# Moving the per-layer vector, spatial and decay loads from the GpSimd queue to the sync queue, with their semaphores rebased to the layer stride

A Trainium2 kernel in raw Bass, reviewed for correctness before it was run.

## The reference

~~~python
import jax
import jax.numpy as jnp
from jax import lax
import numpy as np
D_MODEL = 1024
BATCH = 1
SEQ = 512
DEPTH = 2
EPS = 1e-6
NEG_INF = -1e30
RET_HEADS = 4
RET_DK = 128
RET_DV = 128
RET_CHUNK = 128
RET_ROPE_BASE = 10000.0
SG_GROUPS = 4
SG_DIM = 128
SG_CHUNK = 128
DIL_PAIRS = ((128, 1), (512, 4), (2048, 16))
DIL_HEADS = 4
DIL_HD = 128
DIL_BLOCK = 128
N_DIL = 3
RET_KW = RET_HEADS * RET_DK
RET_W = RET_HEADS * RET_DV
SG_W = SG_GROUPS * SG_DIM
DIL_W = DIL_HEADS * DIL_HD
BRANCH_W = 512
N_BRANCH = 3
D_FF = ((8 * D_MODEL + 3 * 256 - 1) // (3 * 256)) * 256
IN_SPLITS = (RET_KW, RET_KW, RET_W, RET_W, SG_W, SG_W,
             N_DIL * DIL_W, N_DIL * DIL_W, N_DIL * DIL_W, N_BRANCH * D_MODEL)
N_IN = 10752
kernel_name = "hybrid_retention_gmlp_dilated_attention_trunk"
def rms_norm(x, g):
    xf = x.astype(jnp.float32)
    y = xf * lax.rsqrt(jnp.mean(xf * xf, axis=-1, keepdims=True) + EPS)
    return (y * g.astype(jnp.float32)).astype(x.dtype)
def rms_normalize(x):
    xf = x.astype(jnp.float32)
    return xf * lax.rsqrt(jnp.mean(xf * xf, axis=-1, keepdims=True) + EPS)
def layer_norm(x, g, b):
    xf = x.astype(jnp.float32)
    mu = jnp.mean(xf, axis=-1, keepdims=True)
    xc = xf - mu
    var = jnp.mean(xc * xc, axis=-1, keepdims=True)
    return (xc * lax.rsqrt(var + EPS) * g.astype(jnp.float32) + b.astype(jnp.float32)).astype(x.dtype)
def split_cols(z):
    idx, acc = [], 0
    for n in IN_SPLITS[:-1]:
        acc += n
        idx.append(acc)
    return jnp.split(z, idx, axis=-1)
def rotary(x, pos):
    half = x.shape[-1] // 2
    inv = 1.0 / (RET_ROPE_BASE ** (jnp.arange(half, dtype=jnp.float32) / half))
    ang = pos.astype(jnp.float32)[:, None] * inv[None, :]
    cos = jnp.cos(ang)[None, :, None, :]
    sin = jnp.sin(ang)[None, :, None, :]
    xf = x.astype(jnp.float32)
    x1, x2 = xf[..., :half], xf[..., half:]
    return jnp.concatenate([x1 * cos - x2 * sin, x1 * sin + x2 * cos], axis=-1)
def retention(q, k, v):
    B, S, H, dk = q.shape
    dv = v.shape[-1]
    C = RET_CHUNK
    nc = S // C
    log_g = jnp.log1p(-(2.0 ** (-5.0 - jnp.arange(H, dtype=jnp.float32))))
    qc = q.reshape(B, nc, C, H, dk)
    kc = k.reshape(B, nc, C, H, dk) * (dk ** -0.5)
    vc = v.astype(jnp.float32).reshape(B, nc, C, H, dv)
    n = jnp.arange(C, dtype=jnp.float32)
    diff = n[:, None] - n[None, :]
    decay_in = jnp.where(diff >= 0, jnp.exp(log_g[:, None, None] * jnp.maximum(diff, 0.0)), 0.0)
    scores = jnp.einsum('bcnhd,bcmhd->bchnm', qc, kc) * decay_in
    inner = jnp.einsum('bchnm,bcmhe->bcnhe', scores, vc)
    zeta = jnp.exp(log_g[:, None] * (C - 1.0 - n)[None, :])
    chunk_kv = jnp.einsum('bcmhd,hm,bcmhe->bchde', kc, zeta, vc)
    g_chunk = jnp.exp(log_g * C)
    def step(R, s):
        return R * g_chunk[None, :, None, None] + s, R
    R0 = jnp.zeros((B, H, dk, dv), jnp.float32)
    _, R_prev = lax.scan(step, R0, jnp.moveaxis(chunk_kv, 1, 0))
    R_prev = jnp.moveaxis(R_prev, 0, 1)
    xi = jnp.exp(log_g[:, None] * (n + 1.0)[None, :])
    cross = jnp.einsum('bcnhd,bchde,hn->bcnhe', qc, R_prev, xi)
    return (inner + cross).reshape(B, S, H, dv)
def spatial_gating(u, v, ln_g, ln_b, w_s, b_s):
    B, S, _ = v.shape
    nc = S // SG_CHUNK
    v = layer_norm(v, ln_g, ln_b)
    vg = v.reshape(B, nc, SG_CHUNK, SG_GROUPS, SG_DIM)
    mask = jnp.tril(jnp.ones((SG_CHUNK, SG_CHUNK), dtype=bool))
    ws = jnp.where(mask[None], w_s, jnp.zeros_like(w_s))
    mixed = jnp.einsum('gnm,bcmgd->bcngd', ws, vg) + b_s.T[None, None, :, :, None]
    return u * mixed.reshape(B, S, SG_W)
def dilated_window_attention(q, k, v, window, dilation):
    B, S, H, hd = q.shape
    d = dilation
    n_back = window // d
    nprev = -(-n_back // DIL_BLOCK)
    span = d * DIL_BLOCK
    Lp = -(-S // span) * span
    L = Lp // d
    nb = L // DIL_BLOCK
    N = B * d
    def to_sub(t):
        t = jnp.pad(t.astype(jnp.float32), ((0, 0), (0, Lp - S), (0, 0), (0, 0)))
        t = t.reshape(B, L, d, H, hd).transpose(0, 2, 1, 3, 4)
        return t.reshape(N, nb, DIL_BLOCK, H, hd)
    qb, kb, vb = to_sub(q), to_sub(k), to_sub(v)
    def band(t):
        tp = jnp.pad(t, ((0, 0), (nprev, 0), (0, 0), (0, 0), (0, 0)))
        return jnp.concatenate([tp[:, j:j + nb] for j in range(nprev + 1)], axis=2)
    kw, vw = band(kb), band(vb)
    KW = (nprev + 1) * DIL_BLOCK
    i = jnp.arange(DIL_BLOCK)[:, None]
    j = jnp.arange(KW)[None, :]
    dist = i + nprev * DIL_BLOCK - j
    blk = jnp.arange(nb)[:, None, None]
    kpos = (blk - nprev) * DIL_BLOCK + j[None]
    valid = (dist >= 0)[None] & (dist <= n_back)[None] & (kpos >= 0)
    s = jnp.einsum('nbqhd,nbkhd->nbhqk', qb, kw) * (hd ** -0.5)
    s = jnp.where(valid[None, :, None], s, NEG_INF)
    m = jnp.max(s, axis=-1, keepdims=True)
    e = jnp.exp(s - m)
    den = jnp.sum(e, axis=-1, keepdims=True)
    lse = jnp.swapaxes((m + jnp.log(den))[..., 0], 2, 3)
    o = jnp.einsum('nbhqk,nbkhd->nbqhd', e, vw) / jnp.swapaxes(den[..., 0], 2, 3)[..., None]
    def from_sub(t):
        rest = t.shape[3:]
        t = t.reshape((B, d, L) + rest)
        t = jnp.moveaxis(t, 1, 2).reshape((B, Lp) + rest)
        return t[:, :S]
    return from_sub(o), from_sub(lse)
def setup_inputs(seed: int = 0) -> dict:
    key = jax.random.key(seed)
    ks = jax.random.split(key, 16)
    f32 = jnp.float32
    nrm = lambda k, shape: jax.random.normal(k, shape, f32)
    x = nrm(ks[0], (BATCH, SEQ, D_MODEL))
    g_mix = 1.0 + 0.02 * nrm(ks[1], (DEPTH, D_MODEL))
    w_in = nrm(ks[2], (DEPTH, D_MODEL, N_IN)) * D_MODEL ** -0.5
    ret_norm_g = 1.0 + 0.02 * nrm(ks[3], (DEPTH, RET_W))
    sg_ln_g = 1.0 + 0.02 * nrm(ks[4], (DEPTH, SG_W))
    sg_ln_b = 0.02 * nrm(ks[5], (DEPTH, SG_W))
    sg_w = nrm(ks[6], (DEPTH, SG_GROUPS, SG_CHUNK, SG_CHUNK)) * SG_CHUNK ** -0.5
    sg_b = 1.0 + 0.02 * nrm(ks[7], (DEPTH, SG_GROUPS, SG_CHUNK))
    dil_q_norm_g = 1.0 + 0.02 * nrm(ks[8], (DEPTH, DIL_HD))
    dil_k_norm_g = 1.0 + 0.02 * nrm(ks[9], (DEPTH, DIL_HD))
    w_branch = nrm(ks[10], (DEPTH, N_BRANCH, BRANCH_W, D_MODEL)) * BRANCH_W ** -0.5
    w_o = nrm(ks[11], (DEPTH, D_MODEL, D_MODEL)) * D_MODEL ** -0.5
    g_ffn = 1.0 + 0.02 * nrm(ks[12], (DEPTH, D_MODEL))
    w_gate_up = nrm(ks[13], (DEPTH, D_MODEL, 2 * D_FF)) * D_MODEL ** -0.5
    w_down = nrm(ks[14], (DEPTH, D_FF, D_MODEL)) * D_FF ** -0.5
    return {"x": x, "g_mix": g_mix, "w_in": w_in, "ret_norm_g": ret_norm_g,
            "sg_ln_g": sg_ln_g, "sg_ln_b": sg_ln_b, "sg_w": sg_w, "sg_b": sg_b,
            "dil_q_norm_g": dil_q_norm_g, "dil_k_norm_g": dil_k_norm_g,
            "w_branch": w_branch, "w_o": w_o, "g_ffn": g_ffn,
            "w_gate_up": w_gate_up, "w_down": w_down}
def reference(x, g_mix, w_in, ret_norm_g, sg_ln_g, sg_ln_b, sg_w, sg_b,
              dil_q_norm_g, dil_k_norm_g, w_branch, w_o, g_ffn, w_gate_up, w_down):
    B, S, D = x.shape
    pos = jnp.arange(S, dtype=jnp.int32)
    for l in range(DEPTH):
        h = rms_norm(x, g_mix[l])
        z = h @ w_in[l]
        qa, ka, va, ga, ub, vb, qc, kc, vc, gates = split_cols(z)
        qa = rotary(qa.reshape(B, S, RET_HEADS, RET_DK), pos)
        ka = rotary(ka.reshape(B, S, RET_HEADS, RET_DK), pos)
        ya = retention(qa, ka, va.reshape(B, S, RET_HEADS, RET_DV))
        ya = rms_normalize(ya) * ret_norm_g[l].reshape(RET_HEADS, RET_DV).astype(jnp.float32)
        ya = (jax.nn.silu(ga.astype(jnp.float32)) * ya.reshape(B, S, RET_W)).astype(x.dtype)
        yb = spatial_gating(jax.nn.gelu(ub), jax.nn.gelu(vb), sg_ln_g[l], sg_ln_b[l], sg_w[l], sg_b[l])
        qc = rms_normalize(qc.reshape(B, S, N_DIL, DIL_HEADS, DIL_HD)) * dil_q_norm_g[l].astype(jnp.float32)
        kc = rms_normalize(kc.reshape(B, S, N_DIL, DIL_HEADS, DIL_HD)) * dil_k_norm_g[l].astype(jnp.float32)
        vc = vc.reshape(B, S, N_DIL, DIL_HEADS, DIL_HD)
        outs, lses = [], []
        for gi, (win, dil) in enumerate(DIL_PAIRS):
            o, lse = dilated_window_attention(qc[:, :, gi], kc[:, :, gi], vc[:, :, gi], win, dil)
            outs.append(o)
            lses.append(lse)
        wts = jax.nn.softmax(jnp.stack(lses, axis=0), axis=0)
        yc = jnp.sum(wts[..., None] * jnp.stack(outs, axis=0), axis=0)
        yc = yc.reshape(B, S, DIL_W).astype(x.dtype)
        gt = jax.nn.sigmoid(gates.reshape(B, S, N_BRANCH, D).astype(jnp.float32)).astype(x.dtype)
        merged = (gt[:, :, 0] * (ya @ w_branch[l, 0])
                  + gt[:, :, 1] * (yb @ w_branch[l, 1])
                  + gt[:, :, 2] * (yc @ w_branch[l, 2]))
        x = x + merged @ w_o[l]
        h = rms_norm(x, g_ffn[l])
        gate, up = jnp.split(h @ w_gate_up[l], 2, axis=-1)
        x = x + (jax.nn.silu(gate) * up) @ w_down[l]
    return x
_drawn_inputs = setup_inputs
def setup_inputs(seed=0):
    import zlib
    import numpy as np
    out = dict(_drawn_inputs(seed))
    spreads = {}
    factors = {'ret_norm_g': 6.644,
     'sg_ln_g': 8.0,
     'sg_ln_b': 7.469,
     'sg_b': 5.884,
     'dil_q_norm_g': 8.0,
     'dil_k_norm_g': 8.0,
     'g_ffn': 2.948}
    for name, (base, spread) in spreads.items():
        noise = np.random.default_rng([zlib.crc32(name.encode()), seed]).standard_normal(out[name].shape)
        drawn = base * np.exp(spread * noise) if base else spread * noise
        out[name] = jnp.asarray(drawn.astype(out[name].dtype))
    for name, factor in factors.items():
        out[name] = (out[name] * factor).astype(out[name].dtype)
    return out
~~~

## The kernel before

This version passed the check below.

Parts that the change does not touch are left out, as marked.

~~~python
from contextlib import ExitStack
import numpy as np
import concourse.bass as bass
from concourse import mybir
P = 128
D_MODEL = 1024
SEQ = 512
DEPTH = 2
EPS = 1e-6
HEADS = 4
N_GROUP = 3
D_FF = 2816
KT = D_MODEL // P
BLK = SEQ // P
FF_HALF = D_FF // P // 2
DILATIONS = ((128, 1), (512, 4), (2048, 16))
ROPE_BASE = 10000.0
NEG = -1e30
SCALE = float(P) ** -0.5
RAW_SLOTS = 3
PART_SLOTS = 3
ALU = mybir.AluOpType
ACT = mybir.ActivationFunctionType
AX_X = mybir.AxisListType.X
# ... lines 25 to 48 left out
TILES = tiles_of_layer()
AT = {t: i for i, t in enumerate(TILES)}
# ... lines 51 to 58 left out
BLOCKS, SLABS = blocks_of_tiles()
STRIDE = 16 * SLABS
FIRST_USE = {s: min(i for i, b in enumerate(BLOCKS) if any(x[0] == s for x in b)) for s in range(SLABS)}
LAST_BLOCK = {b[0]: (i, b) for i, bs in enumerate(BLOCKS) for b in bs}
PROJECTION_EVENTS = []
for _i, _bs in enumerate(BLOCKS):
    PROJECTION_EVENTS += [("slab", b[0]) for b in _bs[:-1] if LAST_BLOCK[b[0]] == (_i, b)] + [(_i,)]
EVAC_BY_SCALAR = {"v", "rv", "sv", "rg", "su", "gate", "fgate"}
def score_chunks(b):
    return [(0, max(b - 1, 0), min(b, 1) + 1), (1, 0, b + 1), (2, 0, b + 1)]
SBLK = [sum(c[2] for c in score_chunks(b)) for b in range(BLK)]
SOFF = [sum(SBLK[:b]) for b in range(BLK)]
# ... lines 71 to 132 left out
STEPS = schedule()
# ... lines 134 to 145 left out
T_USERS = []
# ... lines 147 to 151 left out
S_USERS = []
# ... lines 153 to 157 left out
SQ_KEYS = keys("square")
STAT_GROUPS = keys("rstd")
PROD_KEYS = [s[1:] for s in STEPS if s[0] == "high" and s[1] != "yc"]
GATE_TILES = [i for i, t in enumerate(TILES) if t[0] in ("gate", "fgate")]
def build(nc, x_in, weights, vecs, spatial, rows, rotation, decay, masks, ident_in, out):
    with ExitStack() as ctx:
        def sb(name, shape, dt=F32):
            return ctx.enter_context(nc.sbuf_tensor(name, shape, dt))
        def signal(name, events):
            return Signal(ctx.enter_context(nc.semaphore(name)), events)
# ... lines 168 to 211 left out
        ret_q, ret_k, ret_g, ret_y = work[:, 3, :], work[:, 4, :], work[:, 5, :], work[:, 8, :]
        merged = [work[:, 9 + n, :] for n in range(KT)]
        gates = [work[:, 17 + n, :] for n in range(2)]
        sg_u = [work[:, n, :] for n in range(HEADS)]
        sg_v = work[:, 4:8, :]
        RS_OFF = [m * SEQ - P * m * (m - 1) // 2 for m in range(BLK)]
        psum = [ctx.enter_context(nc.psum_tensor(f"bank{i}", [P, SEQ], F32)) for i in range(8)]
        main_bank, score_bank, turn_bank = psum[0:2], psum[2:4], psum[4:6]
        out_bank, stat_bank = psum[6], psum[7]
        raw_loaded = [signal(f"raw_loaded{r}", [(s, i) for s in range(r, SLABS, RAW_SLOTS) for i in range(16)])
                      for r in range(RAW_SLOTS)]
        part_high_w = signal("weight_high_ready", keys("split"))
        part_low_w = signal("weight_low_ready", keys("split"))
        tile_done = signal("slab_used_tile_done", PROJECTION_EVENTS)
        slab_used = Signal(tile_done.sem, PROJECTION_EVENTS)
        for i, bs in enumerate(BLOCKS):
            for s in {b[0] for b in bs}:
                if LAST_BLOCK[s] == (i, bs[-1]):
# ... lines 230 to 238 left out
        bcast_done = signal("bcast_done", keys("bcast"))
        product = signal("product_ready", PROD_KEYS)
        high_ready = signal("high_ready", keys("high"))
        low_ready = signal("low_ready", keys("low"))
# ... lines 243 to 245 left out
        scored = signal("scored", [u for u in S_USERS])
        score_taken = signal("score_taken", [u for u in S_USERS])
        max_ready = signal("max_ready", keys("scores"))
        exp_ready = signal("exp_ready", keys("softmax"))
# ... lines 250 to 258 left out
        vector_chain = ctx.enter_context(nc.semaphore("vector_chain"))
        layer_input = ctx.enter_context(nc.semaphore("layer_input"))
        const_loaded = ctx.enter_context(nc.semaphore("const_loaded"))
        consts_set = ctx.enter_context(nc.semaphore("consts_set"))
        vec_loaded = ctx.enter_context(nc.semaphore("vec_loaded"))
        spatial_loaded = ctx.enter_context(nc.semaphore("spatial_loaded"))
        decay_loaded = [ctx.enter_context(nc.semaphore(f"decay_loaded{i}")) for i in range(2)]
        wait_carried = ctx.enter_context(nc.semaphore("wait_carried"))
        out_stored = ctx.enter_context(nc.semaphore("out_stored"))
        PRE_CONST = 16 * 4
        def layer_base(eng, layer):
            base = eng.snap(layer * STRIDE)
            eng.get_value_cache().nocache = True
            return base
        def own_wait(eng):
            eng.sem_inc(wait_carried, 1)
        def tile_stored(i):
            return stored_s if TILES[i][0] in EVAC_BY_SCALAR else stored_v
        def wait_tile_stored(eng, base, i):
            eng.wait_ge(tile_stored(i).sem, tile_stored(i).at(base, i))
        def wait_turn_bank(pe, base, n):
# ... lines 280 to 286 left out
            elif u[1] == "n":
                pe.wait_ge(product.sem, product.at(base, "h", u[2], KT - 1))
            elif u[1] == "k":
                pe.wait_ge(k_scaled.sem, k_scaled.at(base, *u[2:]))
            else:
                pe.wait_ge(product.sem, product.at(base, "yr", u[2]))
        def fill_up(eng, sig):
            eng.sem_inc(sig.sem, STRIDE - sig.count)
        def close(eng, base, sigs):
            for sig in sigs:
                eng.wait_ge(sig.sem, base + sig.count)
                fill_up(eng, sig)
        def parts(key):
            kind = key[0]
            if kind == "h":
                return h_high[:, key[2], :], h_low[:, key[2], :]
            n = {"yc": 0, "ys": 0, "yr": 4, "m": 4, "f": 0}[kind] + key[-1]
            return in_high[:, n, :], in_low[:, n, :]
        def input_tile(i, k):
            t = TILES[i]
            key = {"proj": lambda: ({2: "yc", 0: "yr", 1: "ys"}[t[1]], k),
                   "wo": lambda: ("m", k), "down": lambda: ("f", t[1], k)}.get(
                t[0], lambda: ("h", 1 if t[0] in ("fgate", "fup") else 0, k))()
            return key, parts(key)
        block = ctx.enter_context(nc.Block())
        @block.sync
        def _(sp):
            sp.dma_start(xT[:, :, :], x_in).then_inc(const_loaded, 16)
            def load(base, s, row_of):
                slot = s % RAW_SLOTS
                sp.dma_start(raw[:, slot, :, :].rearrange("p a n -> p (a n)"),
                             weights[bass.ds(row_of, 1)].rearrange("a p n -> (a p) n")).then_inc(
                    raw_loaded[slot].sem, 16)
            for s in range(RAW_SLOTS):
                load(0, s, s)
            sp.dma_start(rot[:, :, :], rotation).then_inc(const_loaded, 16)
            sp.dma_start(mask[:, :, :], masks).then_inc(const_loaded, 16)
            sp.dma_start(ident[:, :], ident_in).then_inc(const_loaded, 16)
            with sp.Fori(0, DEPTH) as layer:
                base = layer_base(sp, layer)
                for s in range(RAW_SLOTS, SLABS + RAW_SLOTS):
                    slot = (s if s < SLABS else s - SLABS) % RAW_SLOTS
                    before = s - RAW_SLOTS if s < SLABS else max(u for u in range(SLABS) if u % RAW_SLOTS == slot)
                    sp.wait_ge(part_low_w.sem, part_low_w.at(base, before))
                    if s >= SLABS:
                        fill_up(sp, raw_loaded[slot])
                    load(base, slot if s >= SLABS else s, layer * SLABS + s)
            for s in range(RAW_SLOTS):
                sp.wait_ge(raw_loaded[s].sem, DEPTH * STRIDE + 16)
            sp.wait_ge(layer_input, DEPTH * STRIDE + 1)
            sp.dma_start(out, xT[:, :, :]).then_inc(out_stored, 16)
            sp.wait_ge(out_stored, 16)
        @block.gpsimd
        def _(pool):
            def load_vecs(layer):
                pool.dma_start(vec[:, :], vecs[bass.ds(layer, 1)].rearrange("a p n -> (a p) n")).then_inc(
                    vec_loaded, 16)
            def load_spatial(layer):
                pool.dma_start(sgw[:, :, :], spatial[bass.ds(layer, 1)].rearrange("a p g n -> (a p) g n")).then_inc(
                    spatial_loaded, 16)
                pool.dma_start(row[:, :, :].rearrange("p r n -> p (r n)"),
                               rows[bass.ds(layer, 1)].rearrange("a r n -> (a r n)").partition_broadcast(P)).then_inc(
                    spatial_loaded, 16)
            load_vecs(0)
            load_spatial(0)
            with pool.Fori(0, DEPTH) as layer:
                base = layer_base(pool, layer)
                pool.wait_ge(layer_input, base + 1)
                for h in range(HEADS):
                    if h >= 2:
                        pool.wait_ge(score_taken.sem, score_taken.at(base, "rscore", h - 2, BLK - 1))
                    own_wait(pool)
                    pool.dma_start(decay_sb[:, h % 2, :], decay[h]).then_inc(decay_loaded[h % 2], 16)
                pool.wait_ge(score_taken.sem, score_taken.at(base, "mix", HEADS - 1))
                own_wait(pool)
                load_spatial(layer + 1)
                pool.wait_ge(product.sem, product.at(base, "h", 1, KT - 1))
                own_wait(pool)
                load_vecs(layer + 1)
            pool.wait_ge(vec_loaded, DEPTH * 16 + 16)
            pool.wait_ge(spatial_loaded, DEPTH * 32 + 32)
        @block.tensor
        def _(pe):
            pe.wait_ge(const_loaded, PRE_CONST)
            pe.wait_ge(consts_set, 2)
            def matmul(o, w, m, start, stop):
                return pe.matmul(o, w, m, start=start, stop=stop)
            def main(base, i):
                o = main_bank[i % 2]
                if i >= 2:
                    wait_tile_stored(pe, base, i - 2)
                blocks = BLOCKS[i]
                for n, (s, place, k) in enumerate(blocks):
                    if FIRST_USE[s] == i and (n == 0 or blocks[n - 1][0] != s):
                        pe.wait_ge(part_low_w.sem, part_low_w.at(base, s))
                    key, (hi, lo) = input_tile(i, k)
                    if key not in seen_inputs:
                        seen_inputs.add(key)
                        pe.wait_ge(low_ready.sem, low_ready.at(base, *key))
                    wh, wl = w_high[:, s % PART_SLOTS, place, :], w_low[:, s % PART_SLOTS, place, :]
                    matmul(o[:, :], wh, hi, n == 0, False)
                    matmul(o[:, :], wh, lo, False, False)
                    last = matmul(o[:, :], wl, hi, False, n == len(blocks) - 1)
                    if LAST_BLOCK[s] == (i, (s, place, k)) and n < len(blocks) - 1:
                        last.then_inc(slab_used.sem, 1)
                last.then_inc(tile_done.sem, 1)
            def stat(base, key):
                group = key[:2]
# ... lines 395 to 408 left out
            def score_target(base, user):
                n = S_USERS.index(user)
                if n >= 2:
                    pe.wait_ge(score_taken.sem, score_taken.at(base, *S_USERS[n - 2]))
                return score_bank[n % 2]
            seen_inputs = set()
            with pe.Fori(0, DEPTH * STRIDE, STRIDE) as base:
                pe.get_value_cache().nocache = True
                for kind, *key in STEPS:
# ... lines 418 to 427 left out
                    elif kind == "vtrans":
                        o = turn(base, (kind,) + key)
                        pe.wait_ge(stored_s.sem, stored_s.at(base, AT[key]))
                        for b in range(BLK):
                            last = pe.transpose(o[:, b * P:(b + 1) * P], vT[:, b * P:(b + 1) * P], ident[:, :])
# ... lines 433 to 449 left out
                    elif kind == "pv":
# ... lines 451 to 462 left out
                        last.then_inc(pv_done.sem, 1)
                    elif kind == "rscore":
                        h, m = key
                        o = score_target(base, ("rscore", h, m))
                        pe.wait_ge(stored_v.sem, stored_v.at(base, AT["rk", h]))
                        matmul(o[:, 0:SEQ - m * P], ret_k[:, m * P:(m + 1) * P], ret_q[:, m * P:SEQ],
                               True, True).then_inc(scored.sem, 1)
                    elif kind == "rpv":
                        h, = key
                        if h == 0:
                            pe.wait_ge(low_ready.sem, low_ready.at(base, "yc", HEADS - 1))
                        else:
                            pe.wait_ge(ret_copied.sem, ret_copied.at(base, h - 1))
                        pe.wait_ge(v_stored.sem, v_stored.at(base, "rv", h))
                        for m in range(BLK):
                            pe.wait_ge(score_taken.sem, score_taken.at(base, "rscore", h, m))
                            last = matmul(out_bank[:, m * P:SEQ], ret_v[:, m, :], ret_s[:, RS_OFF[m]:RS_OFF[m] + SEQ - m * P],
                                          m == 0, m == BLK - 1)
# ... lines 481 to 492 left out
        def _(act):
            act.wait_ge(const_loaded, PRE_CONST)
            act.wait_ge(consts_set, 2)
            with act.Fori(0, DEPTH * STRIDE, STRIDE) as base:
                act.get_value_cache().nocache = True
                act.wait_ge(layer_input, base + 1)
                for kind, *key in STEPS:
                    key = tuple(key)
                    if kind == "split":
                        s, = key
                        act.wait_ge(raw_loaded[s % RAW_SLOTS].sem, base + 16 * (s // RAW_SLOTS + 1))
                        if s >= PART_SLOTS:
                            act.wait_ge(slab_used.sem, slab_used.at(base, "slab", s - PART_SLOTS))
                        act.activation(w_high[:, s % PART_SLOTS, :, :], raw[:, s % RAW_SLOTS, :, :], ACT.Copy).then_inc(
                            part_high_w.sem, 1)
                    elif kind == "evac":
# ... lines 509 to 514 left out
                        if t[0] in ("v", "rv", "sv"):
# ... lines 516 to 519 left out
                            dst, func = vT[:, :], ACT.Gelu_apprx_tanh if t[0] == "sv" else ACT.Copy
                        elif t[0] == "rg":
                            if t[1] > 0:
                                act.wait_ge(product.sem, product.at(base, "yr", t[1] - 1))
                            dst, func = ret_g, ACT.Silu
                        elif t[0] == "su":
                            dst, func = sg_u[t[1]], ACT.Gelu_apprx_tanh
                        else:
                            n = GATE_TILES.index(i)
                            dst, func = gates[n % 2], ACT.Sigmoid if t[0] == "gate" else ACT.Silu
                            if n >= 2:
                                u = TILES[GATE_TILES[n - 2]]
                                j = AT["proj" if u[0] == "gate" else "fup", u[1], u[2]]
                                act.wait_ge(stored_v.sem, stored_v.at(base, j))
                        act.activation(dst, src, func).then_inc(stored_s.sem, 1)
                    elif kind == "square":
# ... lines 536 to 538 left out
                        if key[0] == "n":
                            src = xT[:, key[2], :]
                            if key[1] == 1:
                                act.wait_ge(stored_v.sem, stored_v.at(base, AT["wo", key[2]]))
                        elif key[0] == "c":
                            src = qk[key[2]]
                            act.wait_ge(stored_v.sem, stored_v.at(base, AT["q", key[1], 0] + key[2]))
                        else:
                            src = ret_y[:, :]
# ... lines 548 to 562 left out
                    elif kind == "high":
# ... lines 564 to 566 left out
                        else:
                            act.wait_ge(product.sem, product.at(base, *key))
                            src = prod[:, PROD_KEYS.index(key) % 2, :]
                        act.activation(parts(key)[0], src, ACT.Copy).then_inc(high_ready.sem, 1)
# ... lines 571 to 599 left out
                    elif kind == "ocopy":
                        h, = key
                        act.wait_ge(ret_done.sem, ret_done.at(base, h))
                        if h > 0:
                            act.wait_ge(product.sem, product.at(base, "yr", h - 1))
                        act.activation(ret_y[:, :], out_bank[:, :], ACT.Copy).then_inc(ret_copied.sem, 1)
                    elif kind == "ln":
                        act.wait_ge(ln_var.sem, ln_var.at(base))
                        act.activation(lnstd[:, :], mv[:, :, 1], ACT.Sqrt, bias=eps[:, 0:1]).then_inc(ln_std.sem, 1)
                close(act, base, [part_high_w, stored_s, squared, std_ready, high_ready, v_stored, exp_ready,
                                  probsT_stored, ret_copied, ln_std])
        @block.vector
        def _(dve):
            dve.memset(ones[:, :], 1.0).then_inc(consts_set, 1)
            dve.memset(eps[:, :], EPS).then_inc(consts_set, 1)
            dve.wait_ge(const_loaded, PRE_CONST)
            dve.wait_ge(consts_set, 2)
            dve.sem_inc(layer_input, 1)
            with dve.Fori(0, DEPTH * STRIDE, STRIDE) as base:
                dve.get_value_cache().nocache = True
                chained = [0]
                def chain(ins):
                    ins.then_inc(vector_chain, 1)
                    chained[0] += 1
                    dve.wait_ge(vector_chain, base + chained[0])
                def product_slot(key):
                    n = PROD_KEYS.index(key)
                    if n >= 2:
                        dve.wait_ge(low_ready.sem, low_ready.at(base, *PROD_KEYS[n - 2]))
                    return prod[:, n % 2, :]
                tmp_read = []
                def tmp_free():
                    if tmp_read:
                        sig, key = tmp_read[-1]
                        dve.wait_ge(sig.sem, sig.at(base, *key))
                dve.wait_ge(vec_loaded, base // STRIDE * 16 + 16)
                chain(dve.tensor_tensor(gqk[:, :], vec[:, 20:21], vec[:, 21:22], ALU.mult))
                for kind, *key in STEPS:
                    key = tuple(key)
                    if kind == "split":
                        s, = key
                        dve.wait_ge(part_high_w.sem, part_high_w.at(base, s))
                        dve.tensor_tensor(w_low[:, s % PART_SLOTS, :, :], raw[:, s % RAW_SLOTS, :, :],
                                          w_high[:, s % PART_SLOTS, :, :], ALU.subtract).then_inc(part_low_w.sem, 1)
                    elif kind == "evac":
                        i, = key
                        t = TILES[i]
                        if t[0] in EVAC_BY_SCALAR:
                            continue
                        dve.wait_ge(tile_done.sem, tile_done.at(base, i))
                        src = main_bank[i % 2][:, :]
                        if t[0] in ("q", "k"):
                            dve.tensor_copy(qk[t[2] + (3 if t[0] == "k" else 0)], src).then_inc(stored_v.sem, 1)
                        elif t[0] in ("rq", "rk"):
                            dst = ret_q if t[0] == "rq" else ret_k
                            half = P // 2
                            tmp_free()
                            dve.tensor_tensor(dst, src, rot[:, 0, :], ALU.mult)
                            dve.tensor_tensor(tmp[0:half, :], main_bank[i % 2][half:P, :], rot[half:P, 1, :], ALU.mult)
                            chain(dve.tensor_tensor(tmp[half:P, :], main_bank[i % 2][0:half, :], rot[0:half, 1, :], ALU.mult))
                            dve.tensor_tensor(dst, dst, tmp[:, :], ALU.add).then_inc(stored_v.sem, 1)
                            tmp_read.append((stored_v, (i,)))
                        elif t[0] == "proj":
                            _, br, n = t
                            dve.wait_ge(stored_s.sem, stored_s.at(base, AT["gate", br, n]))
                            g = gates[GATE_TILES.index(AT["gate", br, n]) % 2]
                            if br == 2:
                                dve.tensor_tensor(merged[n], src, g, ALU.mult).then_inc(stored_v.sem, 1)
                            else:
# ... lines 669 to 673 left out
                                else:
                                    dst = product_slot(("m", n))
                                    chain(dve.tensor_tensor(dst, merged[n], tmp[:, :], ALU.add))
                                    dve.sem_inc(product.sem, 1)
                                    dve.sem_inc(stored_v.sem, 1)
                        elif t[0] in ("wo", "down"):
                            dve.tensor_tensor(xT[:, t[-1], :], src, xT[:, t[-1], :], ALU.add).then_inc(stored_v.sem, 1)
                        else:
                            g = AT["fgate", t[1], t[2]]
                            dve.wait_ge(stored_s.sem, stored_s.at(base, g))
                            dst = product_slot(("f", t[1], t[2]))
                            chain(dve.tensor_tensor(dst, src, gates[GATE_TILES.index(g) % 2], ALU.mult))
                            dve.sem_inc(product.sem, 1)
                            dve.sem_inc(stored_v.sem, 1)
                    elif kind == "low":
                        dve.wait_ge(high_ready.sem, high_ready.at(base, *key))
# ... lines 690 to 692 left out
                    elif kind == "rstd":
                        cols = 24 if key[0] == "c" else BLK
                        if key[0] == "n":
                            dve.wait_ge(stat_done.sem, stat_done.at(base, "n", key[1], KT - 1))
                            dve.tensor_reduce(nsum[:, :], stat_bank[:, 0:4 * KT].rearrange("p (n b) -> p b n", b=BLK),
                                              AX_X, ALU.add).then_inc(norm_summed.sem, 1)
                        dve.wait_ge(std_ready.sem, std_ready.at(base, *key))
# ... lines 700 to 717 left out
                    elif kind == "hprod":
                        w, n = key
                        dve.wait_ge(bcast_done.sem, bcast_done.at(base, "n", w))
                        dst = product_slot(("h", w, n))
                        dve.scalar_tensor_tensor(dst, xT[:, n, :], vec[:, 8 * w + n:8 * w + n + 1],
                                                 turn_bank[T_USERS.index(("bcast", "n", w)) % 2][:, :],
                                                 ALU.mult, ALU.mult).then_inc(product.sem, 1)
                    elif kind == "kscale":
                        h, g = key
# ... lines 727 to 731 left out
                    elif kind == "scores":
                        h, b = key
                        at, m = SOFF[b] * P, (1 if b == 0 else 0)
                        for c, (g, _, n) in enumerate(score_chunks(b)):
                            m = (2 - n) if g == 0 else 2 + 4 * (g - 1) + 4 - n
                            dve.wait_ge(scored.sem, scored.at(base, "scores", h, b, c))
                            own_wait(dve)
                            dve.tensor_tensor_reduce(probs[:, at:at + n * P],
                                                     score_bank[S_USERS.index(("scores", h, b, c)) % 2][:, 0:n * P],
                                                     mask[:, m:m + n, :].rearrange("p a n -> p (a n)"), 1.0, -3e38,
                                                     ALU.add, ALU.max, smax[:, b, g:g + 1]).then_inc(score_taken.sem, 1)
                            at += n * P
                        dve.wait_ge(score_taken.sem, score_taken.at(base, "scores", h, b, 2))
                        chain(dve.tensor_tensor(smax2[:, b, :], smax[:, b, :], crow[:, :, b], ALU.mult))
                        dve.tensor_reduce(negm[:, b:b + 1], smax2[:, b, :], AX_X, ALU.max, negate=True).then_inc(
                            max_ready.sem, 1)
                    elif kind == "softmax":
                        h, b = key
                        dve.wait_ge(exp_ready.sem, exp_ready.at(base, h, b))
                        chain(dve.tensor_reduce(dsum[:, b:b + 1], den[:, b, :], AX_X, ALU.add))
                        chain(dve.reciprocal(rden[:, b:b + 1], dsum[:, b:b + 1]))
                        p = probs[:, SOFF[b] * P:(SOFF[b] + SBLK[b]) * P]
                        dve.tensor_scalar(p, p, rden[:, b:b + 1], None, ALU.mult).then_inc(probs_ready.sem, 1)
                    elif kind == "rscore":
                        h, m = key
                        n = SEQ - m * P
                        dve.wait_ge(scored.sem, scored.at(base, "rscore", h, m))
                        dve.wait_ge(decay_loaded[h % 2], base // STRIDE * 32 + 16 * (h // 2 + 1))
                        dve.tensor_tensor(ret_s[:, RS_OFF[m]:RS_OFF[m] + n],
                                          score_bank[S_USERS.index(("rscore", h, m)) % 2][:, 0:n],
                                          decay_sb[:, h % 2, 0:n], ALU.mult).then_inc(score_taken.sem, 1)
                    elif kind == "rscale":
                        h, = key
                        dve.wait_ge(bcast_done.sem, bcast_done.at(base, "r", h))
                        dve.wait_ge(squared.sem, squared.at(base, "r", h))
                        dve.wait_ge(stored_s.sem, stored_s.at(base, AT["rg", h]))
                        dst = product_slot(("yr", h))
                        tmp_free()
                        tmp_read.append((product, ("yr", h)))
                        chain(dve.scalar_tensor_tensor(tmp[:, :], ret_y[:, :], vec[:, 16 + h:17 + h],
                                                       turn_bank[T_USERS.index(("bcast", "r", h)) % 2][:, :],
                                                       ALU.mult, ALU.mult))
                        dve.tensor_tensor(dst, tmp[:, :], ret_g, ALU.mult).then_inc(product.sem, 1)
                    elif kind == "ln":
                        dve.wait_ge(spatial_loaded, base // STRIDE * 32 + 32)
                        chain(dve.tensor_tensor(sgw[:, :, :], sgw[:, :, :],
                                                mask[:, 10:11, :].broadcast_to([P, HEADS, P]), ALU.mult))
                        for c in range(HEADS):
                            dve.wait_ge(v_stored.sem, v_stored.at(base, "sv", c))
                        for b in range(BLK):
                            last = dve.bn_stats(bn6[:, b, :], sg_v[:, b, :])
                        chain(last)
                        own_wait(dve)
                        for b in range(BLK):
                            last = dve.bn_aggr(mv[:, b, :], bn6[:, b, :])
                        last.then_inc(ln_var.sem, 1)
                        dve.wait_ge(ln_std.sem, ln_std.at(base))
                        chain(dve.reciprocal(lnrs[:, :], lnstd[:, :]))
                        for b in range(BLK):
                            last = dve.tensor_scalar(sg_v[:, b, :], sg_v[:, b, :], mv[:, b, 0:1], lnrs[:, b:b + 1],
                                                     ALU.subtract, ALU.mult)
                        chain(last)
                        chain(dve.tensor_tensor(sg_v, sg_v, row[:, 0:1, :].broadcast_to([P, BLK, SEQ]), ALU.mult))
                        dve.tensor_tensor(sg_v, sg_v, row[:, 1:2, :].broadcast_to([P, BLK, SEQ]), ALU.add).then_inc(
                            ln_done.sem, 1)
                    elif kind == "mix":
                        g, = key
                        dve.wait_ge(scored.sem, scored.at(base, "mix", g))
                        dve.wait_ge(stored_s.sem, stored_s.at(base, AT["su", g]))
                        dst = product_slot(("ys", g))
                        src = score_bank[S_USERS.index(("mix", g)) % 2][:, :].rearrange("p (b n) -> p b n", b=BLK)
                        tmp_free()
                        tmp_read.append((product, ("ys", g)))
                        ins = dve.tensor_tensor(tmp[:, :].rearrange("p (b n) -> p b n", b=BLK), src,
                                                row[:, 2:3, g * P:(g + 1) * P].broadcast_to([P, BLK, P]), ALU.add)
                        ins.then_inc(score_taken.sem, 1)
                        dve.wait_ge(score_taken.sem, score_taken.at(base, "mix", g))
                        dve.tensor_tensor(dst, tmp[:, :], sg_u[g], ALU.mult).then_inc(product.sem, 1)
                close(dve, base, [part_low_w, stored_v, norm_summed, rstd_ready, diag_ready, product, low_ready,
                                  k_scaled, score_taken, max_ready, probs_ready, ln_var, ln_done])
                dve.wait_ge(vector_chain, base + chained[0])
                dve.sem_inc(vector_chain, STRIDE - chained[0])
                dve.sem_inc(layer_input, STRIDE)
def _columns():
    ka, va, ga, ub, vb = 512, 1024, 1536, 2048, 2560
    qc = 3072
    kc, vc, gates = qc + 1536, qc + 3072, qc + 4608
    def of(t):
        if t[0] in "qkv":
            return {"q": qc, "k": kc, "v": vc}[t[0]] + t[2] * 512 + t[1] * P
        if t[0] == "gate":
            return gates + t[1] * D_MODEL + t[2] * P
        return {"rq": 0, "rk": ka, "rv": va, "rg": ga, "su": ub, "sv": vb}[t[0]] + t[1] * P
    return of
def _weights(w_in, w_branch, w_o, w_gate_up, w_down):
    of = _columns()
    out = np.empty((DEPTH * SLABS + RAW_SLOTS, P, 8, P), np.float32)
    for layer in range(DEPTH):
        for t, blocks in zip(TILES, BLOCKS):
            if t[0] == "proj":
                src, col, row0 = w_branch[layer, t[1]], t[2] * P, 0
            elif t[0] == "wo":
                src, col, row0 = w_o[layer], t[1] * P, 0
            elif t[0] in ("fgate", "fup"):
                src, col, row0 = w_gate_up[layer], (D_FF if t[0] == "fup" else 0) + (t[1] * FF_HALF + t[2]) * P, 0
            elif t[0] == "down":
                src, col, row0 = w_down[layer], t[2] * P, t[1] * FF_HALF * P
            else:
                src, col, row0 = w_in[layer], of(t), 0
            for s, place, k in blocks:
                r = row0 + k * P
                out[layer * SLABS + s, :, place, :] = src[r:r + P, col:col + P]
    out[DEPTH * SLABS:] = out[:RAW_SLOTS]
    return out.reshape(-1, P, 8 * P)
def _constants():
# ... lines 847 to 852 left out
    rotation = np.stack([np.concatenate([cos, cos]), np.concatenate([sin, -sin])], axis=1)
    log_g = np.log1p(-(2.0 ** (-5.0 - np.arange(HEADS))))
    dist = np.arange(SEQ)[None, :] - np.arange(P)[:, None]
    decay = np.where(dist[None] >= 0, np.exp(log_g[:, None, None] * np.maximum(dist, 0)) * SCALE, 0.0).astype(f)
    q, k = np.arange(P)[:, None], np.arange(P)[None, :]
    causal = k <= q
# ... lines 859 to 863 left out
    masks = np.stack(masks, axis=1).astype(ml_dtypes.bfloat16)
    return rotation.astype(f), decay, masks, np.eye(P, dtype=f)
def kernel(x, g_mix, w_in, ret_norm_g, sg_ln_g, sg_ln_b, sg_w, sg_b, dil_q_norm_g, dil_k_norm_g, w_branch, w_o,
           g_ffn, w_gate_up, w_down):
    import concourse.bacc as bacc
    from concourse.bass_utils import run_bass_kernel_spmd
    def per_layer(a, n):
        return np.asarray(a).reshape(DEPTH, n, P).transpose(0, 2, 1)
    def and_again(a):
        return np.ascontiguousarray(np.concatenate([a, a[-1:]]))
    rotation, decay, masks, ident = _constants()
    arrays = {
        "x_t": np.ascontiguousarray(np.asarray(x)[0].T.reshape(KT, P, SEQ).transpose(1, 0, 2)),
        "weights": _weights(*(np.asarray(a) for a in (w_in, w_branch, w_o, w_gate_up, w_down))),
        "vecs": and_again(np.concatenate([per_layer(g_mix, KT), per_layer(g_ffn, KT), per_layer(ret_norm_g, HEADS),
                                          per_layer(dil_q_norm_g, 1), per_layer(dil_k_norm_g, 1)], axis=2)),
        "spatial": and_again(np.asarray(sg_w).transpose(0, 3, 1, 2)),
        "rows": and_again(np.stack([np.asarray(sg_ln_g), np.asarray(sg_ln_b), np.asarray(sg_b).reshape(DEPTH, -1)],
                                   axis=1)),
        "rotation": rotation, "decay": decay, "masks": masks, "ident": ident,
    }
    nc = bacc.Bacc("TRN2", target_bir_lowering=False, num_devices=1)
    aps = [nc.dram_tensor(name, a.shape, mybir.dt.from_np(a.dtype), kind="ExternalInput").ap()
           for name, a in arrays.items()]
    out = nc.dram_tensor("out_t", (P, KT, SEQ), F32, kind="ExternalOutput").ap()
# ... lines 889 to 893 left out
~~~

## The change

The change removes the GpSimd program and issues the norm vectors, spatial-gating weights, gating rows and decay tables from the sync engine, interleaved with the weight slab stream. Each load is placed behind a chosen slab, so the slab waits pace it and it rarely stalls the stream. The three kinds of load semaphore are topped up to a full `STRIDE` per layer, so the vector engine can wait on `base + n` directly. The GpSimd engine is then left with no work in the kernel.

~~~diff
--- before.py
+++ after.py
@@ -316,10 +316,28 @@
                 slot = s % RAW_SLOTS
                 sp.dma_start(raw[:, slot, :, :].rearrange("p a n -> p (a n)"),
                              weights[bass.ds(row_of, 1)].rearrange("a p n -> (a p) n")).then_inc(
                     raw_loaded[slot].sem, 16)
+            def load_vecs(layer):
+                sp.dma_start(vec[:, :], vecs[bass.ds(layer, 1)].rearrange("a p n -> (a p) n")).then_inc(
+                    vec_loaded, 16)
+            def load_spatial(layer):
+                sp.dma_start(sgw[:, :, :], spatial[bass.ds(layer, 1)].rearrange("a p g n -> (a p) g n")).then_inc(
+                    spatial_loaded, 16)
+                sp.dma_start(row[:, :, :].rearrange("p r n -> p (r n)"),
+                             rows[bass.ds(layer, 1)].rearrange("a r n -> (a r n)").partition_broadcast(P)).then_inc(
+                    spatial_loaded, 16)
+            def load_decay(base, h):
+                if h >= 2:
+                    sp.wait_ge(score_taken.sem, score_taken.at(base, "rscore", h - 2, BLK - 1))
+                sp.dma_start(decay_sb[:, h % 2, :], decay[h]).then_inc(decay_loaded[h % 2], 16)
+            def behind(tile):
+                return max(b[0] for b in BLOCKS[AT[tile]]) + RAW_SLOTS
+            decay_at = {behind(("q", 1, h)): h for h in range(2)} | {behind(("rg", h - 1)): h for h in range(2, HEADS)}
             for s in range(RAW_SLOTS):
                 load(0, s, s)
+            load_vecs(0)
+            load_spatial(0)
             sp.dma_start(rot[:, :, :], rotation).then_inc(const_loaded, 16)
             sp.dma_start(mask[:, :, :], masks).then_inc(const_loaded, 16)
             sp.dma_start(ident[:, :], ident_in).then_inc(const_loaded, 16)
             with sp.Fori(0, DEPTH) as layer:
@@ -330,42 +348,30 @@
                     sp.wait_ge(part_low_w.sem, part_low_w.at(base, before))
                     if s >= SLABS:
                         fill_up(sp, raw_loaded[slot])
                     load(base, slot if s >= SLABS else s, layer * SLABS + s)
+                    if s in decay_at:
+                        load_decay(base, decay_at[s])
+                    if s == behind(("proj", 1, 0)):
+                        sp.wait_ge(score_taken.sem, score_taken.at(base, "mix", HEADS - 1))
+                        sp.wait_ge(spatial_loaded, base + 32)
+                        sp.sem_inc(spatial_loaded, STRIDE - 32)
+                        load_spatial(layer + 1)
+                    if s == behind(("fgate", 0, 4)):
+                        sp.wait_ge(product.sem, product.at(base, "h", 1, KT - 1))
+                        sp.wait_ge(vec_loaded, base + 16)
+                        sp.sem_inc(vec_loaded, STRIDE - 16)
+                        load_vecs(layer + 1)
+                for i in range(2):
+                    sp.wait_ge(decay_loaded[i], base + 32)
+                    sp.sem_inc(decay_loaded[i], STRIDE - 32)
             for s in range(RAW_SLOTS):
                 sp.wait_ge(raw_loaded[s].sem, DEPTH * STRIDE + 16)
+            sp.wait_ge(vec_loaded, DEPTH * STRIDE + 16)
+            sp.wait_ge(spatial_loaded, DEPTH * STRIDE + 32)
             sp.wait_ge(layer_input, DEPTH * STRIDE + 1)
             sp.dma_start(out, xT[:, :, :]).then_inc(out_stored, 16)
             sp.wait_ge(out_stored, 16)
-        @block.gpsimd
-        def _(pool):
-            def load_vecs(layer):
-                pool.dma_start(vec[:, :], vecs[bass.ds(layer, 1)].rearrange("a p n -> (a p) n")).then_inc(
-                    vec_loaded, 16)
-            def load_spatial(layer):
-                pool.dma_start(sgw[:, :, :], spatial[bass.ds(layer, 1)].rearrange("a p g n -> (a p) g n")).then_inc(
-                    spatial_loaded, 16)
-                pool.dma_start(row[:, :, :].rearrange("p r n -> p (r n)"),
-                               rows[bass.ds(layer, 1)].rearrange("a r n -> (a r n)").partition_broadcast(P)).then_inc(
-                    spatial_loaded, 16)
-            load_vecs(0)
-            load_spatial(0)
-            with pool.Fori(0, DEPTH) as layer:
-                base = layer_base(pool, layer)
-                pool.wait_ge(layer_input, base + 1)
-                for h in range(HEADS):
-                    if h >= 2:
-                        pool.wait_ge(score_taken.sem, score_taken.at(base, "rscore", h - 2, BLK - 1))
-                    own_wait(pool)
-                    pool.dma_start(decay_sb[:, h % 2, :], decay[h]).then_inc(decay_loaded[h % 2], 16)
-                pool.wait_ge(score_taken.sem, score_taken.at(base, "mix", HEADS - 1))
-                own_wait(pool)
-                load_spatial(layer + 1)
-                pool.wait_ge(product.sem, product.at(base, "h", 1, KT - 1))
-                own_wait(pool)
-                load_vecs(layer + 1)
-            pool.wait_ge(vec_loaded, DEPTH * 16 + 16)
-            pool.wait_ge(spatial_loaded, DEPTH * 32 + 32)
         @block.tensor
         def _(pe):
             pe.wait_ge(const_loaded, PRE_CONST)
             pe.wait_ge(consts_set, 2)
@@ -631,9 +637,9 @@
                 def tmp_free():
                     if tmp_read:
                         sig, key = tmp_read[-1]
                         dve.wait_ge(sig.sem, sig.at(base, *key))
-                dve.wait_ge(vec_loaded, base // STRIDE * 16 + 16)
+                dve.wait_ge(vec_loaded, base + 16)
                 chain(dve.tensor_tensor(gqk[:, :], vec[:, 20:21], vec[:, 21:22], ALU.mult))
                 for kind, *key in STEPS:
                     key = tuple(key)
                     if kind == "split":
@@ -755,9 +761,9 @@
                     elif kind == "rscore":
                         h, m = key
                         n = SEQ - m * P
                         dve.wait_ge(scored.sem, scored.at(base, "rscore", h, m))
-                        dve.wait_ge(decay_loaded[h % 2], base // STRIDE * 32 + 16 * (h // 2 + 1))
+                        dve.wait_ge(decay_loaded[h % 2], base + 16 * (h // 2 + 1))
                         dve.tensor_tensor(ret_s[:, RS_OFF[m]:RS_OFF[m] + n],
                                           score_bank[S_USERS.index(("rscore", h, m)) % 2][:, 0:n],
                                           decay_sb[:, h % 2, 0:n], ALU.mult).then_inc(score_taken.sem, 1)
                     elif kind == "rscale":
@@ -772,9 +778,9 @@
                                                        turn_bank[T_USERS.index(("bcast", "r", h)) % 2][:, :],
                                                        ALU.mult, ALU.mult))
                         dve.tensor_tensor(dst, tmp[:, :], ret_g, ALU.mult).then_inc(product.sem, 1)
                     elif kind == "ln":
-                        dve.wait_ge(spatial_loaded, base // STRIDE * 32 + 32)
+                        dve.wait_ge(spatial_loaded, base + 32)
                         chain(dve.tensor_tensor(sgw[:, :, :], sgw[:, :, :],
                                                 mask[:, 10:11, :].broadcast_to([P, HEADS, P]), ALU.mult))
                         for c in range(HEADS):
                             dve.wait_ge(v_stored.sem, v_stored.at(base, "sv", c))
~~~

## The check

The check is the build for the chip, then a run in the instruction-level simulator with its race detector on. The run must end, and the outputs must be finite and agree with the reference within bounds. The ways it can end:

A. it passes
B. a data race: two accesses to the same memory (SBUF, PSUM or DRAM) that nothing orders, a PSUM bank conflict among them
C. a semaphore race: a wait that different increments can meet, or an increment or clear that is not ordered with a wait and can change what the wait sees
D. deadlock or hang: instructions wait on each other for ever, whether the build finds the cycle, the simulator stops, or the run times out
E. NaN or inf turns up in an output or on the way
F. wrong values: finite, but they differ from the reference by more than the check allows
G. a read of memory that was never written or still holds another tile's data, or an access out of bounds
H. the build refuses the kernel: no space, an operand or instruction that the hardware rules do not allow, or a check of the builder such as low-precision accumulation
I. the chip stops the program with an error

## The review, before the run

**Semaphore arithmetic.** The tiles total 1360 blocks, so if slabs are packed full at 8 blocks `SLABS` is 170 and `STRIDE` is 2720.
- `vec_loaded` starts at 16. In layer 0 the sync engine waits `base + 16`, adds `STRIDE - 16`, and the next load brings 2736. DVE's layer 1 wait is `base + 16` = 2736. The end value is 2·2720 + 16, which matches the final wait.
- `spatial_loaded` gets two DMAs of 16. Every wait asks for the full 32, so one DMA's partial increments cannot stand in for the other's. The end value is 2·`STRIDE` + 32, as waited.
- Each `decay_loaded[i]` gets 16 for head i and 16 for head i+2, then `STRIDE - 32` after a wait for `base + 32`.

Each top-up comes after DVE's own wait. For spatial the link is `score_taken` "mix" 3, for vectors `product` ("h", 1, 7), and for decay the last `part_low_w` waits of the slab loop. The top-up also precedes the next DMA in sync program order. No wait can be met by a different set of increments.

**Decay buffer across layers.** This deserves the least trust, because `pool.wait_ge(layer_input, base + 1)` is gone and `load_decay` waits for nothing when `h < 2`. In layer 1 the head 0 load overwrites the slot that head 2 read in layer 0.
- The order comes from the slab loop. At `s = behind(("q", 1, 0))` the sync engine has passed `sp.wait_ge(part_low_w.sem, part_low_w.at(base, before))` with layer 1's base.
- DVE raises that count only after its layer 0 `close`, which waits for every `score_taken`. The write-after-read is closed.
- Write-after-write is closed by the wait for `base + 32` at the layer's end.
- Heads 2 and 3 keep the wait on `rscore` h-2.

**Dropped loads.** `decay_at` is a dict keyed by slab, so equal keys would lose a load. Each q or rg tile has eight blocks, a full slab's worth. The largest slab index therefore differs between q(1,0), q(1,1), rg 1 and rg 2.

**Head-of-line deadlock.** A wait in the sync queue now stalls the weight stream. Let p be the named tile's last slab. Slab p+3 is issued before the wait, so only p+4 onward is held. ACT's split of p+4 waits for slab p+1 to be used (`s - PART_SLOTS`).
- proj(1,0): all four ys inputs, hence mix 3, must precede its matmuls. PE uses slab p+1 only afterwards, so mix 3 never needs p+4.
- rg 1 and rg 2: `ret_q` and `ret_k` are single buffers, and DVE's next rq and rk evacuations must follow `rscore` h-2. That step precedes slab p+4. The tile order is hidden, but the rg evacuation's wait on yr `t[1] - 1` shows a per-head order.
- fgate(0,4): `product` ("h", 1, 7) is already needed by fgate(0,0).

The loads also arrive in time. rpv 0 waits for the last yc, so attention precedes retention, and decay 0 and 1 are issued during attention head 0. Decay 2 and 3 follow the split of rg 1 and rg 2.

**Other reuse.** `sgw` and `row` are overwritten after mix 3 is taken, and `vec` after the last h product. Both are the conditions the GpSimd program used.

**Instruction form.** The sync queue already issues dynamic-row loads (`weights[bass.ds(row_of, 1)]`) and static DMAs that carry a wait (the final `out`). A DRAM source such as `rows` may be a partition broadcast. No cast or accumulate is involved, so the Trainium skill's DMA page has nothing that ties these loads to GpSimd. `vecs`, `spatial` and `rows` keep their extra last entry for `layer + 1`. Tile keys such as ("q", 1, 0), ("proj", 1, 0) and ("fgate", 0, 4) match how `AT` is indexed elsewhere.

**Numerics.** Data and arithmetic are unchanged.

The remaining risk is in the hidden schedule and in any hidden wait still written with the old count.

A 88%, B 3%, C 3%, D 3%, E 0.5%, F 0.5%, G 0.5%, H 1%, I 0.5%.

Forecast: A

## The result

The version passed the check.

## Which parts matter

Each of these was run through the same check:

- the change without its part at lines 334 to 336 (from `for s in range(RAW_SLOTS):`) of the kernel before: deadlocked ("DeadlockException: Deadlock detected! / simulate(): machine quiescent with 7 timeline(s) still parked — deadlock: /   core 0 I-10542: parked on SemWait { wait: SyncWait { sync_type: semaphore, id: 105, ant_name: Some("slab_used_tile_done"), wait_mode: sem_ge_reg, wait_value: None, wait_reg: Some("Activation_tmp_10539") }, receive_overhead_ns: 8 }")
- the change without its part at lines 339 to 367 (from `@block.gpsimd`) of the kernel before: failed with a data race ("RaceCondition: Single-core race (core 0) / WRITE(vec) without proper synchronization with prior op WRITE(vec) that updates vec_loaded to 16, but this WRITE only waited on vec_loaded >= 0. Both are SDMA packets (numbered per (queue, engine) ring, over the whole run, in the order their producers registered them): prior is packets on SWDGE queue 0 (qPoolDynamic) engines 0,1,2,3,4,5,6,7,8,9,10,11,12,13,14,15 (#0 on engine 0); current is packets on HWDGE queue of SP (qSPDynamicHW) engines 0,1,2,3,4,5,6,7,8,9,10,11,12,13,14,15 (#4 on engine 0): different DMA q")

## Why

**The move has to be whole, and two runs show it.** Without the part at lines 334 to 336, which holds the loads inside the slab loop, the run deadlocks. The tool line names ACT, parked on `slab_used_tile_done`. By the code, that variant never issues `load_decay`, so DVE's `dve.wait_ge(decay_loaded[h % 2], ...)` can never be met. ACT would then wait on PE, and PE on DVE. Only the ACT end of that chain is printed.

With the old `@block.gpsimd` kept beside the new code, the detector reports two writes of `vec`. One comes from qPoolDynamic and one from qSPDynamicHW, and the second had only waited on `vec_loaded >= 0`. Both programs issue `load_vecs(0)`, and nothing orders them.

**Semaphore totals.** Sync now closes each layer itself.
- `vec_loaded` holds 16 in layer 0. `sp.sem_inc(vec_loaded, STRIDE - 16)` takes it to `STRIDE`, and the next load takes it to `STRIDE + 16`. That is exactly DVE's `base + 16` in layer 1.
- `spatial_loaded` does the same with 32, and `decay_loaded[i]` with 32.

The changed waits on DVE have to go with the top-ups. With the old form, `base // STRIDE * 16 + 16` is 32 in layer 1. The top-up alone would satisfy that before the new vectors land (not run).

**Top-up against wait.** Each top-up sits behind a wait for the value it builds on, as in `sp.wait_ge(spatial_loaded, base + 32)`. It also comes before the next load in the same queue. The first two follow a signal that DVE raises after its own wait: `score_taken` "mix" 3 and `product` ("h", 1, 7).

**`decay_sb` across layers.** For `h < 2`, `load_decay` waits for nothing. Its place after slab `behind(("q", 1, h))` gives it an order. Sync has by then passed `part_low_w.at(base, before)` with the new base. DVE's `close` fills `part_low_w` only up to the next base. The counts beyond it come from the next layer's splits, after `close` has also waited for every `score_taken`. It need not be the sole cover: sync's layer 0 wait on `product` ("h", 1, 7) also follows those reads, since by the data flow that product needs the retention output. No run moved these two loads.

**All four decay loads happen.** `decay_at` is a dict, and equal slab keys would silently drop a load. Sync ends each layer on `sp.wait_ge(decay_loaded[i], base + 32)`, which needs two loads for each `i`. The run ended, so no key collided.

**Waits in the weight queue.** These waits can now hold back the slab stream. Each load is placed `RAW_SLOTS` slabs behind the tile that names it, so that tile's own slabs are already issued. The passing run shows that none of these waits closes a cycle with this tile order.

**What the evidence does not settle.** No run dropped one wait on its own. So it is not shown which of the direct waits, such as `sp.wait_ge(vec_loaded, base + 16)`, is needed and which is covered through DVE. How much slack each placement has is not shown either.

## On a chip

The pass says nothing of speed. The Trainium skill's DMA page says that loads from the sync and GpSimd queues run on the same 16 DMA engines, so the move by itself adds no bandwidth. Whether the waits now inside the weight queue stall the slab stream on a chip rests on nothing shown.

## The review in hindsight

The forecast was right. Two steps decided it. The first was counting each load semaphore over both layers, for example "the next load brings 2736. DVE's layer 1 wait is `base + 16` = 2736". The second was finding a substitute for the removed `pool.wait_ge(layer_input, base + 1)` in the slab loop's `part_low_w` wait.

The second step is sound but compressed. `close` fills `part_low_w` first in its list, before it waits for `score_taken`. So the argument needs the count to be above the new base, which `at(base, before)` gives. The review skipped that detail.

For the dict keys it reasoned from eight blocks per tile, which could be done before the run. The wait `sp.wait_ge(decay_loaded[i], base + 32)` confirms it afterwards, since a lost load would have left that wait unmet. The deadlock argument for rg 1 and rg 2 leaned on a tile order in lines left out, and the review said so.

## What to carry to other kernels

When loads move from one engine's queue to another, remove the old issuer and add every load on the new one. Here a leftover issuer gave a write-write race, and missing loads gave a deadlock that the tool reported on a different semaphore. If the counting scheme changes in the same move, recount increments, top-ups and waits over every loop trip.
